# A change to a kernel

A Trainium2 kernel in Tile. Each change is traced through the code before it is run; then its result is given, and at the end why.

## The inputs

From the reference program:

~~~python
D_MODEL = 1024
BATCH = 1
SEQ = 256
DEPTH = 1
CHUNK = 64
N_META = 16
ATT_HEADS = 8
HEAD_DIM = 64
ATT_WIDTH = ATT_HEADS * HEAD_DIM
Q_BLOCK = 128
SSM_WIDTH = D_MODEL // 2
SSM_GROUP = 16
SSM_GROUPS = SSM_WIDTH // SSM_GROUP
SSM_STATE = 64
N_EXPERTS = 32
TOP_K = 4
D_EXPERT = D_MODEL
SWIGLU_LIMIT = 7.0
SWIGLU_ALPHA = 1.702
LN_EPS = 1e-5
DEEPNORM_ALPHA = (2.0 * DEPTH) ** 0.25
DEEPNORM_BETA = (8.0 * DEPTH) ** -0.25
Q_OFF = 0
K_OFF = Q_OFF + ATT_WIDTH
V_OFF = K_OFF + ATT_WIDTH
F_OFF = V_OFF + ATT_WIDTH
U_OFF = F_OFF + ATT_HEADS
GA_OFF = U_OFF + SSM_WIDTH
GB_OFF = GA_OFF + D_MODEL
IN_COLS = GB_OFF + D_MODEL
kernel_name = "hybrid_fox_s5_moe_deepnorm"
~~~

## The kernel

This version passes the check below. Parts that the changes do not touch are left out, as marked.

~~~python
import math
from contextlib import ExitStack
import concourse.bass as bass
import concourse.tile as tile
from concourse import mybir
from concourse.masks import make_identity
from concourse._compat import with_exitstack
F32 = mybir.dt.float32
F32R = mybir.dt.float32r
BF16 = mybir.dt.bfloat16
I32 = mybir.dt.int32
U32 = mybir.dt.uint32
AF = mybir.ActivationFunctionType
ALU = mybir.AluOpType
AX = mybir.AxisListType
PSUM = bass.MemoryType.PSUM
ENG = mybir.EngineType
P = 128
D = 1024
KD = D // P
SEQ = 256
NMETA = 16
T = SEQ + NMETA
NH = 8
DH = 64
NG = 32
NC_ = 16
# ... lines 28 to 34 stand in the diff
M0 = NMETA // 2
TOPK = 4
CAP = 64
EPS = 1e-5
ALPHA = 2.0 ** 0.25
MAGIC = 12582912.0
NEG = -3.0e38
V_OFF, F_OFF, U_OFF, GA_OFF, GB_OFF, IN_COLS = 1024, 1536, 1544, 2056, 3080, 4104
@with_exitstack
def hybrid_trunk_kernel(ctx: ExitStack, tc: tile.TileContext, x, meta, ln_in_g, ln_in_b, w_in, b_f,
                        w_up_a, w_up_b, w_o, a_re, a_im, log_dt, b_re, b_im, c_re, c_im, ssm_d,
                        w_glu, b_glu, ln1_g, ln1_b, w_router, b_router, w_gate, b_gate, w_up, b_up,
                        w_down, b_down, ln2_g, ln2_b, out):
    nc = tc.nc
    V, S, G, TE = nc.vector, nc.scalar, nc.gpsimd, nc.tensor
    def bc(ap, axis, n):
        a = ap.unsqueeze(axis)
        shape = list(a.shape)
        shape[axis] = n
        return a.broadcast_to(shape)
    x2 = x.rearrange("b t d -> (b t) d")
    out2 = out.rearrange("b t d -> (b t) d")
    const = ctx.enter_context(tc.tile_pool(name="const", bufs=1))
    keep = ctx.enter_context(tc.tile_pool(name="keep", bufs=1))
    wA = ctx.enter_context(tc.tile_pool(name="wA", bufs=NWA))
    front, scan, att = ExitStack(), ExitStack(), ExitStack()
    ps = front.enter_context(tc.tile_pool(name="ps", bufs=6, space=PSUM))
    fk = ctx.enter_context(tc.tile_pool(name="fk", bufs=1, side="right"))
    sp = scan.enter_context(tc.tile_pool(name="sp", bufs=1, side="right"))
    psb = scan.enter_context(tc.tile_pool(name="psb", bufs=1, space=PSUM))
    ap_ = att.enter_context(tc.tile_pool(name="ap", bufs=1, side="right"))
    order = ExitStack()
    order.enter_context(tc.manual_schedule(engines={ENG.PE, ENG.SP}))
    def pst(cols, dt=F32, rows=P):
        t = ps.tile([P, 512], F32, name="ps", tag="ps")
        return t[:rows, :cols]
    xall = ap_.tile([P, 2, D], F32, name="xall", tag="pr1")
    xt = [xall[:, i] for i in range(2)]
    mt = ap_.tile([P, D], F32, name="mt", tag="pr0")
    ident = const.tile([P, P], F32, name="ident")
    make_identity(nc, ident)
    R_ARE, R_AIM, R_L1G, R_L1B, R_L2G, R_L2B, NROW = 16, 32, 48, 56, 64, 72, 80
    R_BGLU, R_D, R_BF, NROW2 = 0, 4, 8, 9
    prow0 = sp.tile([P, P], F32, name="prow0", tag="y", bufs=1)
# ... lines 79 to 93 stand in the diff
        nc.sync.dma_start(xt[0][:, n * 512:(n + 1) * 512], x2[0:P, n * 512:(n + 1) * 512])
    nc.sync.dma_start(mt[:NMETA], meta)
# ... lines 96 to 101 stand in the diff
    nc.sync.dma_start(prow[R_L1G:R_L1G + 8], ln1_g.rearrange("l (k p) -> (l k) p", p=P))
# ... lines 103 to 134 stand in the diff
    qA = keep.tile([P, NH, SEQ], F32, name="qA", tag="gate0")
    kA = keep.tile([P, NH, T], F32, name="kA", tag="gate1")
    wrg = keep.tile([P, KD, NE], F32, name="wrg")
    rsum = keep.tile([P, 2 * NE], F32, name="rsum")
    iot = const.tile([P, CAP], F32, name="iot")
    ioe = const.tile([P, NE], F32, name="ioe")
    tri = const.tile([P, P], BF16, name="tri")
    onesb = const.tile([P, P], BF16, name="onesb")
    def rsqrt_steps(y, hv):
        r = hv.shape[0]
        ti = const.tile([P, 1], I32, name="nti", tag="nti", bufs=3)[:r]
        t = const.tile([P, 1], F32, name="nt", tag="nt", bufs=3)[:r]
# ... lines 147 to 152 left out
    def norm_steps(halves_, res, eps=EPS):
        r = halves_[0].shape[0]
        rs, nm, mv = (t_[:r] for t_ in res)
        st = const.tile([P, 2, 6], F32, name="st", tag="st", bufs=3)[:r]
        va = const.tile([P, 1], F32, name="va", tag="va", bufs=3)[:r]
        for c, h_ in enumerate(halves_):
            yield V.bn_stats(st[:, c], h_)
# ... lines 160 to 163 left out
    def norm_tiles():
        return [const.tile([P, n], F32, name=t_, tag=t_, bufs=5) for t_, n in (("rs", 1), ("nm", 1), ("mv", 2))]
    def steps(n, *gens):
        gens = list(gens)
        while gens and n != 0:
            n -= 1
            gens = [g for g in gens if next(g, None) is not None]
# ... lines 171 to 213 stand in the diff
        return S.copy(uT[:, j], project(wu, j, 0, T))
    res = [norm_tiles() for _ in range(3)]
    gens = [norm_steps([t_[:, 0:512], t_[:, 512:]], r_) for t_, r_ in zip(xt, res)]
    sq = sp.tile([NMETA, D], F32, name="sq", tag="E", bufs=2)
    with tc.manual_schedule(engines={ENG.DVE, ENG.Activation, ENG.Pool}):
        for t_ in (wfp, bz, Mz, qA, kA):
            G.memset(t_, 0.0)
        G.tensor_scalar(prow[0:16].rearrange("j (g p) -> j g p", g=2), bc(ldt, 2, NS), 1.0, 1.0,
                        op0=ALU.mult, op1=ALU.mult)
        pp = pst(16)
        TE.transpose(pp, prow0[:16], ident[:16, :16])
        S.copy(pcol0, pp)
        rs_m, nm_m, sm = (t_[:NMETA] for t_ in res[2])
        va_m = const.tile([P, 1], F32, name="va", tag="va", bufs=3)[:NMETA]
        S.activation(sq, mt[:NMETA], AF.Identity, accum_out=sm[:, 0:1])
        steps(4, gens[0])
        V.tensor_scalar_mul(nm_m, sm[:, 0:1], -1.0 / D)
        S.activation(sq, mt[:NMETA], AF.Square, bias=nm_m, accum_out=sm[:, 1:2])
        steps(4, gens[1], gens[0])
        steps(4, gens[0], gens[1])
        V.tensor_scalar(va_m, sm[:, 1:2], 0.5 / D, 0.5 * EPS, op0=ALU.mult, op1=ALU.add)
        g = rsqrt_steps(rs_m, va_m)
# ... lines 236 to 269 stand in the diff
    S.copy(pcol2[:, :NROW2], pp)
    with tc.issue_after(xn.ins):
        mark = u_tile(1)
    with tc.issue_after(mark.ins):
        for i in range(4):
            G.tensor_scalar(wfp[:, :, 32 * i:32 * i + NH], wf, 1.0, 1.0, op0=ALU.mult, op1=ALU.mult)
        G.memset(ones, 1.0)
        G.tensor_scalar(identb, ident, 1.0, 1.0, op0=ALU.mult, op1=ALU.mult)
        G.memset(cmask, 0.0)
        G.affine_select(out=cmask, in_=cmask, compare_op=ALU.is_ge, fill=NEG, base=0,
                        pattern=[[-1, P]], channel_multiplier=1)
        G.iota(iot, pattern=[[1, CAP]], base=1, channel_multiplier=0, allow_small_or_imprecise_dtypes=True)
        G.iota(ioe, pattern=[[1, NE]], base=0, channel_multiplier=0, allow_small_or_imprecise_dtypes=True)
        G.memset(tri, 1.0)
        G.affine_select(out=tri, in_=tri, compare_op=ALU.is_gt, fill=0.0, base=0,
                        pattern=[[1, P]], channel_multiplier=-1)
        G.memset(onesb, 1.0)
    def pt16(name):
        return sp.tile([P, NPAIR], F32, name=name)
    def texp(dst, src, tag):
        a, n, b = (pt16(f"{tag}{i}") for i in range(3))
        ni = sp.tile([P, NPAIR], I32, name=f"{tag}i")
        V.tensor_scalar(a, src, 88.0, -88.0, op0=ALU.min, op1=ALU.max)
# ... lines 293 to 303 left out
        V.tensor_mul(dst, b, ni.bitcast(F32))
    dt_, mag, th = pt16("dt"), pt16("mag"), pt16("th")
    texp(dt_, col(0, 16), "xa")
    V.tensor_mul(mag, col(R_ARE, 16), dt_)
    texp(mag, mag, "xb")
    V.tensor_mul(th, col(R_AIM, 16), dt_)
# ... lines 310 to 312 left out
    pw2 = sp.tile([P, NLEV], F32, name="pw2")
    for i in range(NLEV):
        G.memset(pw2[:, i:i + 1], float(2 ** i))
    def reduce_2pi(dst, src, n):
        V.tensor_scalar(n, src, 1.0 / (2 * math.pi), MAGIC, op0=ALU.mult, op1=ALU.add)
        V.tensor_scalar_add(n, n, -MAGIC)
        V.scalar_tensor_tensor(dst, n, -C1, src, op0=ALU.mult, op1=ALU.add)
        V.scalar_tensor_tensor(dst, n, -C2, dst, op0=ALU.mult, op1=ALU.add)
        V.scalar_tensor_tensor(dst, n, -C3, dst, op0=ALU.mult, op1=ALU.add)
    reduce_2pi(hf, th, nn)
    NW = NLEV * NPAIR
    aw, nw, hw, h2, sn, cs = (sp.tile([P, NW], F32, name=n, tag=t_, bufs=b_) for n, t_, b_ in
# ... lines 325 to 333 left out
        V.scalar_tensor_tensor(sn, sn, c, h2, op0=ALU.add, op1=ALU.mult)
    V.scalar_tensor_tensor(sn, sn, 1.0, hw, op0=ALU.add, op1=ALU.mult)
    V.tensor_scalar_mul(cs, h2, -1.0 / f(14))
    for c in (1.0 / f(12), -1.0 / f(10), 1.0 / f(8), -1.0 / f(6), 1.0 / f(4), -1.0 / f(2)):
        V.scalar_tensor_tensor(cs, cs, c, h2, op0=ALU.add, op1=ALU.mult)
# ... lines 339 to 345 left out
    are, aim = col(R_ARE, 16), col(R_AIM, 16)
# ... lines 347 to 383 left out
        pt = pst(512)
# ... lines 385 to 419 left out
    def scan_b(u):
        q, j0, h = u // 2, 2 * u, u % 2
        for g2 in range(2):
            r = slice(g2 * NS, (g2 + 1) * NS)
            for o in range(2):
                c0 = 32 + 64 * o + 16 * g2
                G.tensor_scalar(bz[r, :, :, c0:c0 + 16], bb[r, 2 * o:2 * o + 2, j0:j0 + 2], 1.0, 1.0,
                                op0=ALU.mult, op1=ALU.mult)
        ux = sp.tile([P, CH], F32, name="ux", tag="ux", bufs=2)
        for o in range(2):
            S.copy(ux[64 * o:64 * o + 64], uT[64 * h:64 * h + 64, q, o::2])
        bT = sp.tile([P, 2, 2, P], F32, name="bT", tag="bT", bufs=2)
        if h == 0:
            Ms[q] = pst(P)
        pt = pst(512)
        for i in range(2):
            for jj in range(2):
                c, c0 = (2 * i + jj) * P, 32 - 32 * jj
                TE.transpose(pt[:, c:c + P], bz[:, i, jj, c0:c0 + P], ident)
        S.copy(bT.rearrange("p a b n -> p (a b n)"), pt)
        for i in range(2):
            for jj in range(2):
                r, j = slice(64 * h + 32 * jj, 64 * h + 32 * jj + 32), j0 + jj
                TE.matmul(Ms[q][r, r], bz[:, i, jj, 96:128], cT[i][:, 32 * j:32 * j + 32], start=i == 0, stop=i == 1,
                          skip_group_check=True)
        if h == 1:
            for r in (slice(32 * j, 32 * j + 32) for j in range(4)):
                S.copy(Mz[r, q % 2, r], Ms[q][r, r])
            Ms[q] = Mz[:, q % 2]
        W = sp.tile([P, 2, 2, CH], F32, name="W", tag="p1", bufs=3)
        Ws[u] = W, bT, ux
    def scan_u(u):
# ... lines 452 to 457 left out
        ec, es = (bc(E[:, i, 2 * h:2 * h + 2], 2, 2) for i in range(2))
        src = pb[:, :, :2 * CH].rearrange("p j (r n) -> p j r n", r=2)
        p2 = sp.tile([P, 2, 2, CH], F32, name="p2", tag="p2", bufs=3)
        V.tensor_mul(W, src, ec)
        V.tensor_mul(p2, src, es)
        G.tensor_add(W[:, :, 0], W[:, :, 0], p2[:, :, 1])
        G.tensor_sub(W[:, :, 1], W[:, :, 1], p2[:, :, 0])
# ... lines 465 to 467 left out
                V.tensor_tensor_scan(W[:, jj, i], mg, W[:, jj, i], 0.0, ALU.mult, ALU.add)
        p2 = sp.tile([P, 2, 2, CH], F32, name="p2", tag="p2", bufs=3)
        V.tensor_mul(p2, W, es)
        V.tensor_mul(W, W, ec)
# ... lines 472 to 479 stand in the diff
            pys[q] = pst(SEQ)
        py = pys[q]
        W = Ws[u][0]
        for o in range(2):
            for i in range(2):
                for jj in range(2):
                    j, r = 2 * u + jj, 64 * h + 32 * jj
                    c_ = cT[i][:, 32 * j:32 * j + 32] if o else cL[i][:, j]
                    TE.matmul(py[r:r + 32, o * P:(o + 1) * P], c_, W[:, jj, i, M0 - 1 + o:M0 - 1 + o + P],
                              start=o == 0 and i == 0, stop=o == 1 and i == 1, skip_group_check=True)
        if h == 1:
            TE.matmul(py[:, :P], Ms[q], uT[:, q, NMETA::2], start=False, stop=True, skip_group_check=True)
            y = sp.tile([P, T], F32, name="y", tag="y", bufs=1)[:, :SEQ]
            ya = sp.tile([P, T], F32, name="ya", tag="ya", bufs=1)[:, :SEQ]
            V.scalar_tensor_tensor(y.rearrange("p (m o) -> p o m", o=2),
                                   uT[:, q, NMETA:].rearrange("p (m o) -> p o m", o=2), col2(R_D + q),
                                   py.rearrange("p (o m) -> p o m", o=2), op0=ALU.mult, op1=ALU.add)
            S.activation(ya, y, AF.Square)
            V.tensor_scalar(ya, ya, 0.044715, 1.0, op0=ALU.mult, op1=ALU.add)
# ... lines 499 to 520 stand in the diff
    V.tensor_scalar_add(fx, pt, col2(R_BF))
    V.scalar_tensor_tensor(fa, fx, -1.0, fx, op0=ALU.mult, op1=ALU.min)
    S.activation(fa, fa, AF.Exp)
    S.activation(fa, fa, AF.Ln, bias=1.0)
    V.scalar_tensor_tensor(fx, fx, 0.0, fa, op0=ALU.min, op1=ALU.subtract)
    V.tensor_tensor_scan(Ft, ones, fx, 0.0, ALU.mult, ALU.add)
    for par, (ba, b2) in enumerate(((64, 96), (0, 32))):
        with tc.issue_after(amark.ins):
            S.copy(kA[b2:b2 + NH, par::2], bc(ident[b2:b2 + NH, b2 + par:b2 + NH:2], 2, T))
            S.copy(qA[ba:ba + NH, par::2], bc(ident[ba:ba + NH, ba + par:ba + NH:2], 2, SEQ))
        S.mul(kA[ba:ba + NH, par::2], bc(Ft[ba:ba + NH], 1, 4), -1.0)
        S.copy(qA[b2:b2 + NH, par::2], bc(Ft[b2:b2 + NH, NMETA:], 1, 4))
    def k_tile(j):
        pt = project(wk, j, 0, T)
        S.copy(kA[0:64, 2 * j], pt[0:64])
        S.copy(kA[64:128, 2 * j + 1], pt[64:128])
    def q_tile(j):
        pt = project(wq, j, NMETA, T)
        S.mul(qA[0:64, 2 * j], pt[0:64], 0.125)
        S.mul(qA[64:128, 2 * j + 1], pt[64:128], 0.125)
    vT = ap_.tile([P, 4, T], F32, name="vT")
    def v_tile(j):
        S.copy(vT[:, j], project(wv, j, 0, T))
    k_tile(0)
# ... lines 545 to 550 stand in the diff
    scan_b(0)
    scan_u(0)
    scan_b(1)
    tables(1)
# ... lines 555 to 560 left out
    wg = [wslice(GA_OFF)]
    pr = [ap_.tile([P, NH, NMETA + (i + 1) * P], F32, name=f"pr{i}", tag=f"pr{i}") for i in range(2)]
    def scores(h):
        for i in range(2):
            n = NMETA + (i + 1) * P
            sc = pst(n)
            TE.matmul(sc, qA[:, h, i * P:(i + 1) * P], kA[:, h, :n], start=True, stop=False)
            TE.matmul(sc[:, n - P:], identb, cmask, start=False, stop=True)
            sm = ap_.tile([P, 3], F32, name="sm", tag="sm", bufs=4)
            V.reduce_max(sm[:, 0:1], sc, AX.X, negate=True)
            S.activation(pr[i][:, h], sc, AF.Exp, bias=sm[:, 0:1], accum_out=sm[:, 1:2])
            V.reciprocal(sm[:, 2:3], sm[:, 1:2])
            S.mul(pr[i][:, h], pr[i][:, h], sm[:, 2:3])
# ... lines 574 to 595 left out
    wg.append(wslice(GA_OFF + 512))
    vmz = ap_.tile([P, 4, P], F32, name="vmz", tag="vmz")
    G.memset(vmz, 0.0)
    for j in range(4):
        for g in range(2):
            h = 2 * j + g
            S.copy(vmz[g * 64:g * 64 + 64, j, 16 * h:16 * h + 16], vT[g * 64:g * 64 + 64, j, 0:NMETA])
    vm = ap_.tile([P, 512], F32, name="vm")
    vn = ap_.tile([P, 2, 512], F32, name="vn", tag="vn")
    for dst, src in ((vm, lambda j: vmz[:, j]), (vn[:, 0], lambda j: vT[:, j, 16:144]),
                     (vn[:, 1], lambda j: vT[:, j, 144:272])):
        pt = pst(512)
        for j in range(4):
            TE.transpose(pt[:, j * P:(j + 1) * P], src(j), ident)
        S.copy(dst, pt)
    scan_u(5)
    scan_b(6)
    pm = ap_.tile([P, SEQ], F32, name="pm")
    pt = pst(SEQ)
    for i in range(2):
        pmc = ap_.tile([P, NH, NMETA], F32, name="pmc", tag="pmc", bufs=2)
# ... lines 617 to 624 stand in the diff
        for g in range(2):
            h = 2 * j + g
            pt = pst(384)
            TE.transpose(pt[:, 0:P], pr[0][:, h, 16:144], ident)
            TE.transpose(pt[:, P:2 * P], pr[1][:, h, 16:144], ident)
            TE.transpose(pt[:, 2 * P:3 * P], pr[1][:, h, 144:272], ident)
            pT = ap_.tile([P, 384], F32, name="pT", tag="pT", bufs=4)
            S.copy(pT, pt)
            pTs.append(pT)
        TE.matmul(pa, vm[:, j * P:(j + 1) * P], pm, start=True, stop=False, skip_group_check=True)
        for g in range(2):
            h = 2 * j + g
            TE.matmul(pa[g * 64:g * 64 + 64], vn[:, 0, h * 64:h * 64 + 64], pTs[g][:, 0:256],
                      start=False, stop=False, skip_group_check=True)
        for g in range(2):
# ... lines 640 to 649 stand in the diff
    scan_b(7)
    values(3)
    att.close()
    moe = ExitStack()
    wC = moe.enter_context(tc.tile_pool(name="wC", bufs=NWC, reuse_waits="tile"))
    pools = {"wA": wA, "wC": wC, "fk": fk, "keep": keep}
# ... lines 656 to 663 stand in the diff
    def expert_load(w, e, qtr, load=True):
# ... lines 665 to 672 stand in the diff
            nc.sync.dma_start(t_, w[0, e, qtr * 256:qtr * 256 + 256].rearrange("(k p) n -> p k n", p=P))
        return t_
    def prefetch(n):
        seq = [(w, e, qtr) for e in range(2) for w in (w_gate, w_up) for qtr in range(4)]
        seq += [(w_down, e, qtr) for qtr in range(4) for e in range(2)]
        for _ in range(n):
            w, e, qtr = seq[nload[0]]
            ready[(w.tensor.name, e, qtr)] = expert_load(w, e, qtr)
    prefetch(2)
    gate = [keep.tile([P, KD, SEQ], F32, name=f"gate{i}", tag=f"gate{i}") for i in range(2)]
    def gate_tile(i, hf_, j):
        S.activation(gate[i][:, 4 * hf_ + j], project(wg[2 * i + hf_], j, NMETA, T), AF.Tanh, scale=0.5)
# ... lines 685 to 690 left out
    wua = slab(w_up_a[0], 4)
    gate_tile(0, 1, 0)
    gate_tile(0, 1, 1)
    scan_out(6)
    gate_tile(0, 1, 2)
# ... lines 696 to 711 stand in the diff
    scan_out(7)
    up_a(2)
    up_a(3)
    wg.append(wslice(GB_OFF + 512))
# ... lines 716 to 719 left out
    wB = moe.enter_context(tc.tile_pool(name="wB", bufs=NWB, reuse_waits="tile"))
    pools["wB"] = wB
    wo = []
    for i in range(4):
        t_ = wB.tile([P, 2048], F32, name="w", tag="w").rearrange("p (k n) -> p k n", n=D)
        nc.sync.dma_start(t_, w_o[0, 256 * i:256 * i + 256].rearrange("(k p) n -> p k n", p=P))
        wo.append(t_)
# ... lines 727 to 734 left out
    wg_ = slab(w_glu[0], 4)
    for j in range(4):
        gate_tile(1, 1, j)
    prefetch(NWB - 4)
# ... lines 739 to 773 stand in the diff
    posm = keep.tile([P, 2, NE], F32, name="posm")
    over = keep.tile([P, 2, NE], F32, name="over")
    norms = [None, None]
    def raw(i):
        with tc.high_priority(offset=HP):
            rs, nm, mv = res_ = norm_tiles()
            g = norm_steps(po[i], res_, EPS / ALPHA ** 2)
            for n in range(2):
                steps(1, g)
                S.copy(z1[:, i, n * 512:n * 512 + 512], po[i][n])
            steps(-1, g)
            nb = mk.tile([P, NE], F32, name="nb", tag="nb")
            V.scalar_tensor_tensor(nb, rsum[:, :NE], nm, rsum[:, NE:], op0=ALU.mult, op1=ALU.add)
        norms[i] = rs, nm, nb
    def normed(i):
        rs, nm, _ = norms[i]
        S.activation(z1[:, i, :512], z1[:, i, :512], AF.Identity, scale=rs, bias=nm)
        V.tensor_scalar(z1[:, i, 512:], z1[:, i, 512:], rs, nm, op0=ALU.mult, op1=ALU.add)
    z1T = [None, None]
    xy = keep.tile([P, 2, KD, P], F32, name="xy", tag="gate0")
    XT = xy[:, 0]
    Ysb = xy[:, 1].rearrange("p k n -> p (k n)")
    def affine(k, out_, in_):
        if k % 2:
            V.tensor_scalar(out_, in_, col(R_L1G + k), col(R_L1B + k), op0=ALU.mult, op1=ALU.add)
        else:
            S.activation(out_, in_, AF.Identity, scale=col(R_L1G + k), bias=col(R_L1B + k))
    def transposed(i):
        z1T[i] = xy[:, 1] if i else fk.tile([P, KD, P], F32, name="z1T", tag="y2T")
        for k4 in range(2):
            pt = pst(512)
            for k in range(4):
                TE.transpose(pt[:, k * P:(k + 1) * P], z1[:, i, (4 * k4 + k) * P:(4 * k4 + k + 1) * P], ident)
            S.copy(z1T[i][:, 4 * k4:4 * k4 + 4].rearrange("p k n -> p (k n)"), pt)
    def route(i):
        pl = pst(NE)
        for k in range(KD):
            TE.matmul(pl, z1T[i][:, k], wrg[:, k], start=k == 0, stop=k == KD - 1)
# ... lines 812 to 817 left out
        with tc.high_priority(offset=HP):
# ... lines 819 to 822 left out
            V.tensor_tensor(oh, bc(ioe, 1, TOPK), bc(f8[:, :TOPK], 2, NE), ALU.is_equal)
            with nc.allow_low_precision(reason="sums of zeros and ones"):
                V.tensor_reduce(maskb[:, i], oh.rearrange("p j e -> p e j"), AX.X, ALU.add)
        return m8, oh
    def positions(i):
        pq = pst(NE)
# ... lines 829 to 832 left out
    def weigh(i, m8, oh):
        wt = mk.tile([P, 8], F32, name="wt", tag="wt")
        V.tensor_scalar_mul(wt[:, 4:5], m8[:, 0:1], -1.0)
        S.activation(wt[:, 0:4], m8[:, 0:4], AF.Exp, bias=wt[:, 4:5], accum_out=wt[:, 5:6])
        V.reciprocal(wt[:, 6:7], wt[:, 5:6])
        V.tensor_scalar_mul(wt[:, 0:4], wt[:, 0:4], wt[:, 6:7])
# ... lines 839 to 853 stand in the diff
            TE.matmul(pts[k // 4][:, (k % 4) * P:(k % 4 + 1) * P], z1[:, i, k * P:(k + 1) * P],
                      sel[:, i].rearrange("p e s -> p (e s)"), start=i == 0 and k % 4 == 0, stop=i == 1,
                      skip_group_check=True)
    def select(sel, p, i0, i1):
        V.tensor_tensor(sel[:, i0:i1], iot.unsqueeze(1).unsqueeze(1).broadcast_to([P, i1 - i0, 2, CAP]),
                        bc(posm[:, i0:i1, 2 * p:2 * p + 2], 3, CAP), ALU.is_equal)
    sel0 = mk.tile([P, 2, 2, CAP], F32, name="sel0", tag="sel0", bufs=1)
# ... lines 861 to 870 stand in the diff
        elif k == 3:
            r0 = route(0)
        elif k == 5:
            positions(0)
# ... lines 875 to 881 stand in the diff
    r1 = route(1)
    positions(1)
    select(sel0, 0, 1, 2)
    gather_mm(pts0, sel0, 1)
    for k in range(KD):
# ... lines 887 to 889 left out
    pq = pst(NE)
    for i in range(2):
        TE.matmul(pq, onesb, maskb[:, i], start=i == 0, stop=i == 1)
    cnt = keep.tile([P, NE + 1], F32, name="cnt")
    cnti = keep.tile([P, NE + 1], I32, name="cnti")
    V.tensor_copy(cnt[:, 0:NE], pq)
    V.reduce_max(cnt[:, NE:NE + 1], cnt[:, 0:NE], AX.X)
    V.tensor_copy(cnti, cnt)
    front.close()
    mp = moe.enter_context(tc.tile_pool(name="mp", bufs=1, side="right", reuse_waits="tile"))
    pg = moe.enter_context(tc.tile_pool(name="pg", bufs=2, space=PSUM, reuse_waits="tile"))
    py_ = moe.enter_context(tc.tile_pool(name="py", bufs=1, space=PSUM, reuse_waits="tile"))
    px = moe.enter_context(tc.tile_pool(name="px", bufs=2, space=PSUM, reuse_waits="tile"))
    ups = fk.tile([P, 2, 512], F32, name="ups", tag="y2T")
    acc = keep.tile([P, 2, D], F32, name="acc", tag="acc")
    def broadcast(r, n):
        pt = px.tile([P, 512], F32, name="px", tag="px")
        for k in range(4):
            TE.matmul(pt[:, k * P:(k + 1) * P], col(r + 4 * n + k).broadcast_to([P, P]), ident,
                      start=k == 0, stop=k == 3, skip_group_check=True)
        return pt
    def residual():
        for n in range(2):
            ns = slice(n * 512, n * 512 + 512)
            pg_, pb_ = broadcast(R_L1G, n), broadcast(R_L1B, n)
            for i in range(2):
                a = acc[:, i, ns]
                V.scalar_tensor_tensor(a, z1[:, i, ns], ALPHA, pg_, op0=ALU.mult, op1=ALU.mult)
                V.scalar_tensor_tensor(a, pb_, ALPHA, a, op0=ALU.mult, op1=ALU.add)
    def weights(p, sel):
        V.tensor_mul(sel, sel, bc(comb[:, :, 2 * p:2 * p + 2], 3, CAP))
        pt = px.tile([P, 512], F32, name="px", tag="px")
        for i in range(2):
            TE.transpose(pt[:, i * P:(i + 1) * P], sel[:, i].rearrange("p e s -> p (e s)"), ident)
        selT = mp.tile([P, SEQ], F32, name="selT", tag="selT", bufs=2)
        S.copy(selT, pt[:, :SEQ])
        return selT
    def gather(p):
        sel = mp.tile([P, 2, 2, CAP], F32, name="sel", tag="sel", bufs=1)
        select(sel, p, 0, 2)
        if p:
# ... lines 931 to 933 left out
            for k in range(KD):
# ... lines 935 to 957 left out
    def activate(e, pgt, put):
        up = ups[:, e % 2]
        V.tensor_scalar_min(pgt, pgt, 7.0)
        S.activation(up, pgt, AF.Sigmoid, scale=1.702)
        V.tensor_mul(up, up, pgt)
        V.tensor_scalar(put, put, 7.0, -7.0, op0=ALU.min, op1=ALU.max)
        V.scalar_tensor_tensor(up, put, 1.0, up, op0=ALU.add, op1=ALU.mult)
        return up
    def act_T(up):
        pt = px.tile([P, 512], F32, name="px", tag="px")
        for j in range(4):
            TE.transpose(pt[:, j * P:(j + 1) * P], up[:, j * P:(j + 1) * P], ident)
        aT = mp.tile([P, 4, 2, CAP], F32, name="aT", tag="aT", bufs=2)
        S.copy(aT.rearrange("p j h s -> p (j h s)"), pt)
        return aT
    def down(p, aTs, between=None):
        Yp = [py_.tile([P, 512], F32, name="Yp", tag=f"Yp{n}") for n in range(2)]
        for qtr in range(4):
# ... lines 976 to 978 left out
            for k, n in ((0, 0), (0, 1), (1, 0), (1, 1)):
                half, j = qtr // 2, 2 * (qtr % 2) + k
                for g in range(2):
                    TE.matmul(Yp[n][64 * g:64 * g + 64], aTs[g][:, j, half],
                              wd[g][:, k, n * 512:n * 512 + 512],
                              start=qtr == 0 and k == 0, stop=qtr == 3 and k == 1, skip_group_check=True)
        V.tensor_copy(Ysb[:, :512], Yp[0])
        S.copy(Ysb[:, 512:], Yp[1])
    def combine(p, selT):
        for i in range(2):
            for n in range(2):
# ... lines 990 to 992 left out
                V.tensor_add(acc[:, i, ns], acc[:, i, ns], pt)
    def down_bias(i):
        pt = px.tile([P, 512], F32, name="px", tag="px")
        bs = slice(2 * NE, 3 * NE)
        TE.matmul(pt[bs, 0:P], comb[:, i], ident, start=True, stop=True)
        cbT = mp.tile([P, SEQ], F32, name="cbT", tag="sel", bufs=1)[:, :P]
        V.tensor_copy(cbT[bs], pt[bs, 0:P])
        for n in range(2):
            pt = px.tile([P, 512], F32, name="px", tag="px")
            ns = slice(n * 512, n * 512 + 512)
            TE.matmul(pt, cbT[bs], bias[bs, ns], start=True, stop=True)
            V.tensor_add(acc[:, i, ns], acc[:, i, ns], pt)
    gb2 = []
    def norm_rows():
        gb2.append(keep.tile([P, 2, D], F32, name="gb2", tag="gate1"))
        for j, r in enumerate((R_L2G, R_L2B)):
            for n in range(2):
                S.copy(gb2[0][:, j, n * 512:n * 512 + 512], broadcast(r, n))
# ... lines 1011 to 1030 left out
    for qtr in range(3):
        for g in range(2):
            e = NE - 2 + g
            ready[w_down.tensor.name, e, qtr] = expert_load(w_down, e, qtr)
    lasts = [expert_load(w_down, NE - 2 + g, 3, load=False) for g in range(2)]
    for k in range(2):
        for g in range(2):
            part_load(lasts[g], w_down, NE - 2 + g, 3, k)
            ready[w_down.tensor.name, NE - 2 + g, 3] = lasts[g]
# ... lines 1040 to 1048 stand in the diff
                TE.transpose(pt[:, i * P:(i + 1) * P], z1[:, i, k * P:(k + 1) * P], ident)
            affine(k, h1Td[:, k], pt[:, :SEQ])
# ... lines 1051 to 1069 stand in the diff
                        pts = []
                        for ws, bb_, r, tag in ((wg_e, br, 0, "pg"), (wu_e, bu, 32, "pu")):
                            pt = pg.tile([P, 512], F32, name=tag, tag=tag)
                            TE.matmul(pt, ones[r:r + 1, 0:P], bb_[:, ns], start=True, stop=False)
                            for k in range(KD):
                                TE.matmul(pt, h1Td[:, k, i * P:(i + 1) * P], ws[k // 2][:, k % 2, ns],
                                          start=False, stop=k == KD - 1)
                            pts.append(pt)
                        V.tensor_scalar_min(a, pts[0], 7.0)
                        S.activation(sg, a, AF.Sigmoid, scale=1.702)
                        V.tensor_mul(sg, sg, a)
                        V.tensor_scalar(a, pts[1], 7.0, -7.0, op0=ALU.min, op1=ALU.max)
                        V.scalar_tensor_tensor(a, a, 1.0, sg, op0=ALU.add, op1=ALU.mult)
                        pt = px.tile([P, 512], F32, name="px", tag="px")
                        for j in range(4):
# ... lines 1085 to 1091 stand in the diff
                        pt = px.tile([P, 512], F32, name="px", tag="px")
                        for k in range(KD):
                            TE.matmul(pt, aT[:, k, i * P:(i + 1) * P], wd_e[k // 2][:, k % 2, ns],
                                      start=k == 0, stop=k == KD - 1)
                        V.scalar_tensor_tensor(acc[:, i, ns], pt, over[:, i, bass.ds(e, 1)], acc[:, i, ns],
                                               op0=ALU.mult, op1=ALU.add)
    with tc.manual_schedule(engines={ENG.PE, ENG.SP, ENG.DVE, ENG.Activation, ENG.Pool}):
        fin = [[pg.tile([P, 512], F32, name=t_, tag=t_) for t_ in ("pg", "pu")] for _ in range(2)]
        def sums(i):
            for n in range(2):
                TE.matmul(fin[i][n], ident, acc[:, i, n * 512:n * 512 + 512], start=True, stop=False)
# ... lines 1103 to 1106 left out
        def store(i, ns):
            (nc.scalar if i else nc.sync).dma_start(out2[i * P:(i + 1) * P, ns], acc[:, i, ns])
        def centred(i, c0, c1):
            ns = slice(c0, c1)
            V.scalar_tensor_tensor(acc[:, i, ns], fin[i][c0 // 512][:, c0 % 512:c0 % 512 + c1 - c0], res[i][2][:, 0:1],
                                   gm[:, ns], op0=ALU.subtract, op1=ALU.mult)
        def shifted(i, c0, c1):
            ns = slice(c0, c1)
            V.scalar_tensor_tensor(acc[:, i, ns], acc[:, i, ns], res[i][0], bt_[:, ns], op0=ALU.mult, op1=ALU.add)
            store(i, ns)
        def on_pool(i, c0, c1):
            ns = slice(c0, c1)
            S.activation(acc[:, i, ns], fin[i][c0 // 512][:, c0 % 512:c0 % 512 + c1 - c0], AF.Identity,
                         scale=res[i][0], bias=res[i][1])
            G.tensor_mul(acc[:, i, ns], acc[:, i, ns], gm[:, ns])
            G.tensor_add(acc[:, i, ns], acc[:, i, ns], bt_[:, ns])
# ... lines 1123 to 1141 left out
_INS = ["x", "meta", "ln_in_g", "ln_in_b", "w_in", "b_f", "w_up_a", "w_up_b", "w_o", "ssm_a_re", "ssm_a_im",
        "ssm_log_dt", "ssm_b_re", "ssm_b_im", "ssm_c_re", "ssm_c_im", "ssm_d", "w_glu", "b_glu", "ln1_g", "ln1_b",
        "w_router", "b_router", "w_gate", "b_gate", "w_up", "b_up", "w_down", "b_down", "ln2_g", "ln2_b"]
_OUTS = [((1, 256, 1024), "float32")]
def kernel(**inputs):
# ... lines 1147 to 1153 left out
    for name in _INS:
        a = _np.ascontiguousarray(inputs[name])
        arrays[f"in_{name}_dram"] = a
        args.append(nc.dram_tensor(f"in_{name}_dram", a.shape, _mybir.dt.from_np(a.dtype), kind="ExternalInput").ap())
    for i, (shape, dtype) in enumerate(_OUTS):
        dt = _mybir.dt.from_np(_np.dtype(dtype))
        args.append(nc.dram_tensor(f"out_{i}_dram", shape, dt, kind="ExternalOutput").ap())
# ... lines 1161 to 1164 left out
~~~

## The check

Each version is built for the chip and then run in the instruction-level simulator with its race detector on. The run must end, and the outputs must be finite and agree with the reference within bounds. A version can fail by a data race, a semaphore race, a deadlock, NaN or inf, wrong values, a read of memory that it has not written, or a refusal by the build. The simulator fills memory that was never written with NaN and refuses most reads of bytes that still belong to an earlier tile. Tile gives a tile its slot at its first write; tiles of one tag take their slots in the order in which the code first writes them, while other ready work may be reordered; a deadlock over slots is found when the kernel is built.

## Change 1, to the kernel above

~~~diff
--- before.py
+++ after.py
@@ -28,7 +28,7 @@
 NS = 64
 NPAIR = NG // 2
 NE = 32
-NWA, NWB, NWC = 4, 7, 4
+NWA, NWB, NWC = 6, 7, 5
 NLEV = 9
 HP = 120
 CH = T // 2
@@ -79,15 +79,15 @@
     prow = sp.tile([P, P], F32, name="prow")
     prow2 = sp.tile([P, P], F32, name="prow2", tag="ya", bufs=1)
     ldt = sp.tile([16, 2], F32, name="ldt")
-    def slab(src, kt, parts=2):
-        n = src.shape[1] // 2
+    def slab(src, kt):
+        n = src.shape[1]
         src = src.rearrange("(k p) n -> p k n", p=P)
-        vs = []
-        for i in range(2):
-            v_ = wA.tile([P, 2048], F32, name="w", tag="w")[:, :kt * n].rearrange("p (k n) -> p k n", n=n)
-            nc.sync.dma_start(v_, src[:, :, i * n:(i + 1) * n])
-            vs.append(v_)
-        return vs
+        nk, ks = 2048 // n, []
+        for k0 in range(0, kt, nk):
+            v_ = wA.tile([P, 2048], F32, name="w", tag="w").rearrange("p (k n) -> p k n", n=n)
+            nc.sync.dma_start(v_, src[:, k0:k0 + nk])
+            ks += [v_[:, k] for k in range(nk)]
+        return ks
     def wslice(c0):
         return slab(w_in[0, :, c0:c0 + 512], KD)
     for n in range(2):
@@ -96,6 +96,7 @@
     nc.sync.dma_start(xt[1], x2[P:2 * P, :])
     nc.sync.dma_start(prow0[0:8], ln_in_g.rearrange("(k p) -> k p", p=P))
     nc.sync.dma_start(prow0[8:16], ln_in_b.rearrange("(k p) -> k p", p=P))
+    wu = wslice(U_OFF)
     nc.sync.dma_start(ldt, log_dt.rearrange("l (j g) -> (l j) g", g=2))
     nc.sync.dma_start(prow[R_ARE:R_ARE + 16], a_re.rearrange("l (j g) p -> (l j) (g p)", g=2))
     nc.sync.dma_start(prow[R_AIM:R_AIM + 16], a_im.rearrange("l (j g) p -> (l j) (g p)", g=2))
@@ -103,32 +104,28 @@
     nc.sync.dma_start(prow[R_L1B:R_L1B + 8], ln1_b.rearrange("l (k p) -> (l k) p", p=P))
     nc.sync.dma_start(prow[R_L2G:R_L2G + 8], ln2_g.rearrange("l (k p) -> (l k) p", p=P))
     nc.sync.dma_start(prow[R_L2B:R_L2B + 8], ln2_b.rearrange("l (k p) -> (l k) p", p=P))
-    wu = wslice(U_OFF)
-    wf = sp.tile([P, KD, NH], F32, name="wf")
-    nc.sync.dma_start(wf, w_in[0, :, F_OFF:U_OFF].rearrange("(k p) n -> p k n", p=P))
     G.memset(prow2[:NROW2], 0.0)
     nc.sync.dma_start(prow2[R_BGLU:R_BGLU + 4], b_glu.rearrange("l (k p) -> (l k) p", p=P))
     nc.sync.dma_start(prow2[R_D:R_D + 4], ssm_d.rearrange("l (q g) c -> (l q) (g c)", g=8))
     nc.sync.dma_start(prow2[R_BF:R_BF + 1].rearrange("o (a b) -> o a b", b=32)[:, :, :NH], bc(b_f, 1, 4))
-    bt = [ap_.tile([P, NPAIR, NC_], F32, name=f"bt{i}", tag="pT", bufs=4) for i in range(2)]
-    for t_, a in zip(bt, (b_re, b_im)):
-        nc.sync.dma_start(t_, a.rearrange("l (j g) p c -> (l g p) j c", g=2))
     ctt = ap_.tile([P, 2, 4, NS], F32, name="ctt", tag="vmz")
     ct = [ctt[:, i] for i in range(2)]
     for t_, a in zip(ct, (c_re, c_im)):
         nc.sync.dma_start(t_, a.rearrange("l (q g) c p -> (l g c) q p", g=8))
+    bt = [ap_.tile([P, NPAIR, NC_], F32, name=f"bt{i}", tag="pT", bufs=4) for i in range(2)]
+    for t_, a in zip(bt, (b_re, b_im)):
+        nc.sync.dma_start(t_, a.rearrange("l (j g) p c -> (l g p) j c", g=2))
+    wf = sp.tile([P, KD, NH], F32, name="wf")
+    nc.sync.dma_start(wf, w_in[0, :, F_OFF:U_OFF].rearrange("(k p) n -> p k n", p=P))
     wk = wslice(512)
+    wq = wslice(0)
     wr = sp.tile([P, KD, NE], F32, name="wr")
     brow = sp.tile([1, NE], F32, name="brow")
-    nc.sync.dma_start(wr, w_router[0].rearrange("(k p) n -> p k n", p=P))
-    nc.sync.dma_start(brow, b_router)
     identb = ap_.tile([P, P], BF16, name="identb")
-    identr = const.tile([P, P], F32R, name="identr")
     cmask = ap_.tile([P, P], BF16, name="cmask")
     ones = const.tile([P, T], F32, name="ones")
     warm = const.tile([P, 1], F32, name="warm")
     S.activation(warm, ident[:, 0:1], AF.Identity)
-    S.copy(identr, ident)
     wfp = ap_.tile([P, KD, P], F32, name="wfp", tag="vn")
     bz = sp.tile([P, 2, 2, 160], F32, name="bz")
     Mz = sp.tile([P, 2, P], F32, name="Mz")
@@ -171,43 +168,15 @@
     pcol0 = sp.tile([P, 16], F32, name="pcol0")
     pcol = keep.tile([P, NROW], F32, name="pcol")
     pcol2 = keep.tile([P, 16], F32, name="pcol2")
-    hTh = fk.tile([P, KD, T], F32R, name="hTh", tag="hTh")
-    hTl = fk.tile([P, KD, T], F32R, name="hTl", tag="hTl")
+    hT = fk.tile([P, KD, T], F32, name="hT", tag="hT")
     def col(r, n=1):
         return pcol[:, r:r + n]
     def col2(r, n=1):
         return pcol2[:, r:r + n]
-    def lo(eng, dst, full, hi):
-        eng.tensor_sub(dst, full, hi.bitcast(F32))
-    whs = fk.tile([P, 4, 512], F32R, name="whs", tag="whs")
-    wls = fk.tile([P, 4, 512], F32R, name="wls", tag="wls")
-    piece = [0]
-    def halves(views, w=P, low=True, hi=()):
-        out = []
-        with tc.high_priority(offset=HP):
-            for v_, eng in views:
-                nk = v_.shape[1]
-                i = piece[0] % 4
-                piece[0] += 1
-                wh, wl = (t_[:, i, :nk * w].rearrange("p (k n) -> p k n", n=w) for t_ in (whs, wls))
-                if eng in hi:
-                    V.tensor_copy(wh, v_)
-                else:
-                    S.copy(wh, v_)
-                if low:
-                    lo(eng, wl, v_, wh)
-                out += [(wh[:, k], wl[:, k]) for k in range(nk)] if low else [(wh, wl)]
-        return out
-    def mm3(pt, lh, ll, rh, rl, first, last):
-        TE.matmul(pt, lh, rh, start=first, stop=False)
-        TE.matmul(pt, lh, rl, start=False, stop=False)
-        TE.matmul(pt, ll, rh, start=False, stop=last)
     def project(w, j, n0, n1):
-        v_ = w[j // 2][:, :, (j % 2) * P:(j % 2 + 1) * P]
-        hl = halves([(v_[:, 0:4], V), (v_[:, 4:8], G)])
         pt = pst(n1 - n0)
         for k in range(KD):
-            mm3(pt, *hl[k], hTh[:, k, n0:n1], hTl[:, k, n0:n1], k == 0, k == KD - 1)
+            TE.matmul(pt, w[k][:, j * P:(j + 1) * P], hT[:, k, n0:n1], start=k == 0, stop=k == KD - 1)
         return pt
     uT = sp.tile([P, 4, T], F32, name="uT")
     def u_tile(j):
@@ -236,34 +205,25 @@
         steps(-1, gens[0], gens[1], g)
         V.tensor_mul(nm_m, nm_m, rs_m)
         xn = S.activation(xt[0], xt[0], AF.Identity, scale=res[0][0], bias=res[0][1])
-        pp = pst(NROW)
-        TE.transpose(pp, prow[:NROW], ident[:NROW, :NROW])
-        V.tensor_copy(pcol, pp)
-        w0 = halves([(wu[0][:, 0:4, 0:P], V), (wu[0][:, 4:8, 0:P], G)], low=False)
         for n in range(2):
             ns = slice(n * 512, n * 512 + 512)
             V.tensor_scalar(xt[1][:, ns], xt[1][:, ns], res[1][0], res[1][1], op0=ALU.mult, op1=ALU.add)
             G.tensor_scalar(mt[:NMETA, ns], mt[:NMETA, ns], res[2][0][:NMETA], res[2][1][:NMETA],
                             op0=ALU.mult, op1=ALU.add)
-        lo(V, w0[0][1], wu[0][:, 0:4, 0:P], w0[0][0])
-        lo(G, w0[1][1], wu[0][:, 4:8, 0:P], w0[1][0])
         for k in range(KD):
             pt = pst(T)
             ks = slice(k * P, (k + 1) * P)
             for i in range(2):
                 TE.transpose(pt[:, NMETA + i * P:NMETA + (i + 1) * P], xt[i][:, ks], ident)
             TE.transpose(pt[:, 0:NMETA], mt[:NMETA, ks], ident[:NMETA, :NMETA])
-            hf_ = sp.tile([P, T], F32, name="hf_", tag="p2", bufs=3)
-            eng = G if k in (1, 3, 5) else V
-            S.activation(hf_, pt, AF.Identity, scale=pcol0[:, k:k + 1], bias=pcol0[:, 8 + k:9 + k])
-            if eng is G:
-                G.tensor_scalar(hTh[:, k], hf_, 1.0, 1.0, op0=ALU.mult, op1=ALU.mult)
+            if k % 2:
+                V.tensor_scalar(hT[:, k], pt, pcol0[:, k:k + 1], pcol0[:, 8 + k:9 + k], op0=ALU.mult, op1=ALU.add)
             else:
-                V.tensor_copy(hTh[:, k], hf_)
-            lo(eng, hTl[:, k], hf_, hTh[:, k])
-        pt = pst(T)
-        for k in range(KD):
-            mm3(pt, *(t_[:, k % 4] for t_ in w0[k // 4]), hTh[:, k], hTl[:, k], k == 0, k == KD - 1)
+                S.activation(hT[:, k], pt, AF.Identity, scale=pcol0[:, k:k + 1], bias=pcol0[:, 8 + k:9 + k])
+        pt = project(wu, 0, 0, T)
+        pp = pst(NROW)
+        TE.transpose(pp, prow[:NROW], ident[:NROW, :NROW])
+        V.tensor_copy(pcol, pp)
         amark = S.copy(uT[:, 0], pt)
     pp = pst(NROW2)
     TE.transpose(pp, prow2[:NROW2], ident[:NROW2, :NROW2])
@@ -472,8 +432,6 @@
         G.tensor_sub(W[:, :, 0, M0 - 1:], W[:, :, 0, M0 - 1:], p2[:, :, 1, M0 - 1:])
         G.tensor_add(W[:, :, 1, M0 - 1:], W[:, :, 1, M0 - 1:], p2[:, :, 0, M0 - 1:])
     y2T = fk.tile([P, 4, SEQ], F32, name="y2T", tag="y2T", bufs=1)
-    y2hl = keep.tile([P, 2, 4, SEQ], F32R, name="y2hl", tag="acc")
-    y2h, y2l = y2hl[:, 0], y2hl[:, 1]
     def scan_out(u):
         q, h = u // 2, u % 2
         if h == 0:
@@ -499,22 +457,10 @@
             V.tensor_mul(ya, ya, y)
             S.activation(ya, ya, AF.Tanh, scale=math.sqrt(2.0 / math.pi))
             V.scalar_tensor_tensor(y2T[:, q], ya, 1.0, y, op0=ALU.add, op1=ALU.mult)
-            S.copy(y2h[:, q], y2T[:, q])
-            lo(G, y2l[:, q], y2T[:, q], y2h[:, q])
     tables(0)
     u_tile(2)
     u_tile(3)
-    wsum = sp.tile([P, 2, NE], F32, name="wsum")
-    G.tensor_mul(wrg, wr, bc(col(R_L1B, KD), 2, NE))
-    V.tensor_reduce(wsum[:, 1], wrg.rearrange("p k n -> p n k"), AX.X, ALU.add)
-    G.tensor_mul(wrg, wr, bc(col(R_L1G, KD), 2, NE))
-    V.tensor_reduce(wsum[:, 0], wrg.rearrange("p k n -> p n k"), AX.X, ALU.add)
-    V.tensor_add(wsum[0:1, 1], wsum[0:1, 1], brow)
-    pt = pst(2 * NE)
-    TE.matmul(pt, ones[:, 0:P], wsum.rearrange("p a n -> p (a n)"), start=True, stop=True)
-    S.copy(rsum, pt)
-    wq = wslice(0)
-    pt = project([wfp], 0, 0, T)
+    pt = project([wfp[:, k] for k in range(KD)], 0, 0, T)
     fx = sp.tile([P, T], F32, name="fx", tag="y", bufs=1)
     fa = sp.tile([P, T], F32, name="fa", tag="ya", bufs=1)
     Ft = ap_.tile([P, T], F32, name="Ft")
@@ -545,6 +491,8 @@
     k_tile(1)
     k_tile(2)
     wv = wslice(V_OFF)
+    nc.sync.dma_start(wr, w_router[0].rearrange("(k p) n -> p k n", p=P))
+    nc.sync.dma_start(brow, b_router)
     k_tile(3)
     q_tile(0)
     q_tile(1)
@@ -617,8 +565,8 @@
         S.copy(pmc, pr[i][:, :, 0:NMETA])
         TE.transpose(pt[:, i * P:(i + 1) * P], pmc.rearrange("p h s -> p (h s)"), ident)
     S.copy(pm, pt)
-    yahl = keep.tile([P, 2, 4, SEQ], F32R, name="yahl", tag="z1")
-    yah, yal = yahl[:, 0], yahl[:, 1]
+    ya_ = keep.tile([P, 2, 4, SEQ], F32, name="ya_", tag="z1")
+    yaT, ybT = ya_[:, 0], ya_[:, 1]
     def values(j):
         pa = pst(SEQ)
         pTs = []
@@ -640,10 +588,18 @@
             h = 2 * j + g
             TE.matmul(pa[g * 64:g * 64 + 64, P:], vn[:, 1, h * 64:h * 64 + 64], pTs[g][:, 256:384],
                       start=False, stop=True, skip_group_check=True)
-        S.mul(yah[:, j], pa, 0.5 / ALPHA)
-        V.scalar_tensor_tensor(yal[:, j], pa, 0.5 / ALPHA, yah[:, j].bitcast(F32), op0=ALU.mult, op1=ALU.subtract)
+        S.mul(yaT[:, j], pa, 0.5 / ALPHA)
     values(0)
     scan_out(4)
+    wsum = sp.tile([P, 2, NE], F32, name="wsum")
+    G.tensor_mul(wrg, wr, bc(col(R_L1B, KD), 2, NE))
+    V.tensor_reduce(wsum[:, 1], wrg.rearrange("p k n -> p n k"), AX.X, ALU.add)
+    G.tensor_mul(wrg, wr, bc(col(R_L1G, KD), 2, NE))
+    V.tensor_reduce(wsum[:, 0], wrg.rearrange("p k n -> p n k"), AX.X, ALU.add)
+    V.tensor_add(wsum[0:1, 1], wsum[0:1, 1], brow)
+    pt = pst(2 * NE)
+    TE.matmul(pt, ones[:, 0:P], wsum.rearrange("p a n -> p (a n)"), start=True, stop=True)
+    S.copy(rsum, pt)
     values(1)
     values(2)
     scan_u(6)
@@ -656,8 +612,14 @@
     ready = {}
     nload = [0]
     slots = [("wC", "w")] * NWC + [("wB", "w")] * (NWB - 4) + [("wA", "w")] * NWA + [("keep", "gate1")]
-    slots += [("wB", "w")] * 4 + [("fk", t_) for t_ in ("whs", "wls", "hTh", "hTl")]
+    slots += [("wB", "w")] * 4 + [("fk", "hT")]
     first = slots[:NWC + NWB + NWA - 3] + [("keep", "acc")] + slots[NWC + NWB + NWA - 3:]
+    def homes():
+        out = list(first)
+        while len(out) < 12 * NE:
+            out += [s_ for s_ in slots if s_ != ("keep", "gate1") or len(out) < 12 * NE - 40]
+        return out[:12 * NE]
+    home = homes()
     def part_load(t_, w, e, qtr, k):
         r = 256 * qtr + 128 * k
         nc.sync.dma_start(t_[:, k], w[0, e, r:r + 128])
@@ -665,8 +627,7 @@
         key = (w.tensor.name, e, qtr)
         if key in ready:
             return ready.pop(key)
-        n = nload[0]
-        pool, tag = first[n] if n < len(first) else slots[(n - len(first)) % len(slots)]
+        pool, tag = home[nload[0]]
         nload[0] += 1
         t_ = pools[pool].tile([P, 2048], F32, name="w", tag=tag).rearrange("p (k n) -> p k n", n=D)
         if load:
@@ -696,16 +657,13 @@
     gate_tile(0, 1, 3)
     wg.append(wslice(GB_OFF))
     prefetch(2)
-    def up(w, yh, yl, d):
-        n = w[0].shape[2] // P
-        v_ = w[d // n][:, :, (d % n) * P:(d % n + 1) * P]
-        hl = halves([(v_, G if d % 2 else V)])
+    def up(w, y, d):
         pt = pst(SEQ)
         for k in range(4):
-            mm3(pt, *hl[k], yh[:, k], yl[:, k], k == 0, k == 3)
+            TE.matmul(pt, w[k][:, d * P:(d + 1) * P], y[:, k], start=k == 0, stop=k == 3)
         return pt
     def up_a(d):
-        pt = up(wua, yah, yal, d)
+        pt = up(wua, yaT, d)
         V.scalar_tensor_tensor(gate[0][:, d], gate[0][:, d], 1.0, pt, op0=ALU.add, op1=ALU.mult)
     up_a(0)
     up_a(1)
@@ -739,35 +697,28 @@
     wub = slab(w_up_b[0], 4)
     bh = mk.tile([P, 4], F32, name="bh")
     V.tensor_scalar_mul(bh, col2(R_BGLU, 4), 0.5)
-    ybh, ybl = yah, yal
     for j in range(4):
-        pt = up(wg_, y2h, y2l, j)
+        pt = up(wg_, y2T, j)
         tg = mk.tile([P, SEQ], F32, name="tg", tag="tg")
         S.activation(tg, pt, AF.Tanh, scale=0.25, bias=bh[:, j:j + 1])
-        V.scalar_tensor_tensor(tg, tg, 1.0, y2T[:, j], op0=ALU.add, op1=ALU.mult)
-        S.copy(ybh[:, j], tg)
-        lo(V, ybl[:, j], tg, ybh[:, j])
+        V.scalar_tensor_tensor(ybT[:, j], tg, 1.0, y2T[:, j], op0=ALU.add, op1=ALU.mult)
     po = [pw.tile([P, 2, 512], F32, name="po", tag="po"), [pst(512), pst(512)]]
     po[0] = [po[0][:, n] for n in range(2)]
     for i in range(2):
         for k in range(KD):
             ts = slice(NMETA + i * P, NMETA + (i + 1) * P)
             pt = po[i][k // 4][:, (k % 4) * P:(k % 4 + 1) * P]
-            for j, h_ in enumerate((hTh, hTl)):
-                TE.matmul(pt, h_[:, k, ts], identr, start=j == 0 and k % 4 == 0, stop=False, skip_group_check=True)
+            TE.matmul(pt, hT[:, k, ts], ident, start=k % 4 == 0, stop=False, skip_group_check=True)
     bias = bp.tile([3 * NE, D], F32, name="bias")
     for j, src in enumerate((b_gate, b_up, b_down)):
         nc.sync.dma_start(bias[NE * j:NE * j + NE], src[0])
-    mTh = fk.tile([P, KD, SEQ], F32R, name="mTh", tag="hTh")
-    mTl = fk.tile([P, KD, SEQ], F32R, name="mTl", tag="hTl")
+    mT = fk.tile([P, KD, SEQ], F32, name="mT", tag="hT")
     prefetch(NWA)
     for d in range(KD):
-        pt = up(wub, ybh, ybl, d)
+        pt = up(wub, ybT, d)
         m2 = mk.tile([P, SEQ], F32, name="m2", tag="m2")
         V.scalar_tensor_tensor(m2, gate[1][:, d], 1.0, pt, op0=ALU.add, op1=ALU.mult)
-        V.scalar_tensor_tensor(m2, m2, 0.125 / ALPHA, gate[0][:, d], op0=ALU.mult, op1=ALU.add)
-        S.copy(mTh[:, d], m2)
-        lo(V, mTl[:, d], m2, mTh[:, d])
+        V.scalar_tensor_tensor(mT[:, d], m2, 0.125 / ALPHA, gate[0][:, d], op0=ALU.mult, op1=ALU.add)
     z1 = keep.tile([P, 2, D], F32, name="z1", tag="z1")
     comb = keep.tile([P, 2, NE], F32, name="comb")
     maskb = keep.tile([P, 2, NE], BF16, name="maskb")
@@ -839,15 +790,12 @@
         V.tensor_mul(oh, oh, bc(wt[:, 0:4], 2, NE))
         V.tensor_reduce(comb[:, i], oh.rearrange("p j e -> p e j"), AX.X, ALU.add)
         V.scalar_tensor_tensor(over[:, i], posm[:, i], float(CAP), comb[:, i], op0=ALU.is_gt, op1=ALU.mult)
-    def mm3_acc(pt, lh, ll, rh, rl, last):
-        TE.matmul(pt, lh, rh, start=False, stop=False, skip_group_check=True)
-        TE.matmul(pt, lh, rl, start=False, stop=False, skip_group_check=True)
-        TE.matmul(pt, ll, rh, start=False, stop=last, skip_group_check=True)
+    def output(i, k):
+        for n in range(2):
+            TE.matmul(po[i][n], mT[:, k, i * P:(i + 1) * P], wo[k // 2][:, k % 2, n * 512:n * 512 + 512],
+                      start=False, stop=k == KD - 1, skip_group_check=True)
     for k in range(KD):
-        v_ = wo[k // 2][:, k % 2].rearrange("p (a n) -> p a n", a=2)
-        hl = halves([(v_[:, 0:1], V), (v_[:, 1:2], G)], w=512)
-        for n in range(2):
-            mm3_acc(po[0][n], mTh[:, k, 0:P], mTl[:, k, 0:P], *hl[n], k == KD - 1)
+        output(0, k)
     raw(0)
     def gather_mm(pts, sel, i):
         for k in range(KD):
@@ -861,10 +809,7 @@
     pts0 = pw.tile([P, 2, 512], F32, name="po", tag="po")
     pts0 = [pts0[:, n] for n in range(2)]
     for k in range(KD):
-        v_ = wo[k // 2][:, k % 2].rearrange("p (a n) -> p a n", a=2)
-        hl = halves([(v_[:, 0:1], V), (v_[:, 1:2], G)], w=512)
-        for n in range(2):
-            mm3_acc(po[1][n], mTh[:, k, P:], mTl[:, k, P:], *hl[n], k == KD - 1)
+        output(1, k)
         if k == 1:
             transposed(0)
             normed(0)
@@ -875,7 +820,7 @@
             select(sel0, 0, 0, 1)
         elif k == 6:
             gather_mm(pts0, sel0, 0)
-    prefetch(2 + 4 + 4)
+    prefetch(NWC + 4)
     raw(1)
     transposed(1)
     normed(1)
@@ -1040,9 +985,13 @@
     order.close()
     anyc = nc.values_load(cnti[0:1, NE:NE + 1], min_val=0, max_val=SEQ)
     with tc.If(anyc > CAP):
-        def slot(pool):
-            return pool.tile([P, 2048], F32, name="w", tag="w")
-        h1Td = slot(wB).rearrange("p (k t) -> p k t", k=KD)
+        free = [s_ for s_ in slots if s_ != ("keep", "gate1")]
+        for s_ in home[-8:]:
+            free.remove(s_)
+        def slot(n):
+            pool, tag = free[n]
+            return pools[pool].tile([P, 2048], F32, name="w", tag=tag)
+        h1Td = slot(0).rearrange("p (k t) -> p k t", k=KD)
         for k in range(KD):
             pt = px.tile([P, 512], F32, name="px", tag="px")
             for i in range(2):
@@ -1051,19 +1000,19 @@
         with tc.For_i(0, NE, 1) as e:
             ce = nc.values_load(cnti[0:1, bass.ds(e, 1)], min_val=0, max_val=SEQ)
             with tc.If(ce > CAP):
-                def weights_of(w, pool):
+                def weights_of(w, n):
                     ts = []
                     for qtr in range(4):
-                        ts.append(slot(pool).rearrange("p (k n) -> p k n", n=D))
+                        ts.append(slot(n + qtr).rearrange("p (k n) -> p k n", n=D))
                         nc.sync.dma_start(ts[-1], w[0, bass.ds(e, 1), qtr * 256:qtr * 256 + 256]
                                           .rearrange("o (k p) n -> p (o k) n", p=P))
                     return ts
-                scr = slot(wC)
+                scr = slot(1)
                 a, sg, br, bu = scr[:, 0:512], scr[:, 512:1024], scr[0:1, 1024:], scr[32:33, 1024:]
                 nc.sync.dma_start(br, b_gate[0, bass.ds(e, 1), :])
                 nc.sync.dma_start(bu, b_up[0, bass.ds(e, 1), :])
-                aT = slot(wB).rearrange("p (k t) -> p k t", k=KD)
-                wg_e, wu_e = weights_of(w_gate, wB), weights_of(w_up, wA)
+                aT = slot(2).rearrange("p (k t) -> p k t", k=KD)
+                wg_e, wu_e = weights_of(w_gate, 3), weights_of(w_up, 7)
                 for i in range(2):
                     for n in range(2):
                         ns = slice(n * 512, n * 512 + 512)
@@ -1085,7 +1034,7 @@
                             TE.transpose(pt[:, j * P:(j + 1) * P], a[:, j * P:(j + 1) * P], ident)
                         V.tensor_copy(aT[:, 4 * n:4 * n + 4, i * P:(i + 1) * P],
                                       pt.rearrange("p (k t) -> p k t", k=4))
-                wd_e = weights_of(w_down, wA)
+                wd_e = weights_of(w_down, 7)
                 for i in range(2):
                     for n in range(2):
                         ns = slice(n * 512, n * 512 + 512)
~~~

### Trace

1. The diff, hunk by hunk.
 - NWA 4→6 and NWC 4→5, slots of [P,2048] F32 (8192 bytes per partition).
 - `slab` splits by K rows and returns one view per k.
 - DMA order on SP: `wu` earlier, `wq` with `wk`, `wr`/`brow` after `wv`; `bt`, `ctt`, `wf` reordered; `identr` gone.
 - `hTh/hTl/whs/wls`, `halves`, `mm3` go; one `hT` (tag "hT") and plain F32 matmuls come.
 - `pcol` transpose moves behind `project(wu, 0, 0, T)`.
 - `y2hl` (tag "acc") goes; the `wsum` block moves behind `scan_out(4)`.
 - `yahl` becomes `ya_` (tag "z1") with `yaT`, `ybT`.
 - `slots` is rewritten and `homes()` is added.
 - `up`, `po`, `mT`, `output` use single F32 operands.
 - `prefetch(2 + 4 + 4)` becomes `prefetch(NWC + 4)`.
 - The overflow path takes its slots from `free`.

2. Space. Growth: wA 2 × 8192 = 16384, wC 8192, together 24576. Removed: whs and wls 4·512·4 = 8192 each, one of the hT pair 8·272·4 = 8704, identr 512, together 25600. The net is −1024 bytes once wC is open and −9216 before. `acc` still sets its tag to 8192, `ya_` equals the old 2·4·256·4, and an expert tile of 8192 fits tag "hT" (8704). No overflow arises from the change.

3. `slab` shapes. For `wslice`, n=512 gives nk=4, k0=0 and 4: two slots, 8 views [P,512]. `w_up_a` has n=1024, nk=2: two slots, 4 views. `w_glu` is 512 wide, so one slot, 4 views. `project` reads `w[k][:, j * P:(j + 1) * P]`, j≤3; `up` reads d≤7 in 1024 columns and j≤3 in 512. The `wfp` call passes `[wfp[:, k] for k in range(KD)]`, 128 columns, j=0. All indices stay inside.

4. wA rotation with six slots: wu 2, wk 2, wq 2; wv reuses wu; wg[0] reuses wk; wg[1] reuses wq; wua reuses wv; GB_OFF reuses wg[0]; GB_OFF+512 reuses wg[1]. Does SP, kept in code order, wait for something behind itself? `u_tile(3)` and `k_tile(3)` stand before the wv and wg[0] loads respectively. The last q tiles are left out; a PE read of wq depends on no later load, so it can run even if SP stands, as long as no read of a later load stands before it in PE's order. wg_ and wub take slots of wua and GB_OFF. No up_a call is printed after wg_, and a PE read of wua would not need a later SP load anyway. No cycle.

5. Early order. Pool's `prow[0:16]` operation needs `ldt`, now behind wu on SP; the wu slots are fresh, so SP does not stop there. `prow2` DMAs wait only for a memset. PE runs eight transposes groups, then `project(wu,...)`, then the prow transpose; DVE's `tensor_copy(pcol, pp)` follows the odd hT writes, ACT's `uT` copy follows the even ones. At k=0 ACT writes hT[:,0], at k=1 DVE, at k=7 DVE: all eight planes of T=272 columns are written before the project reads them. Columns 0:16 come from mt, 16:272 from the two x tiles. The PSUM reads are on ACT and DVE, none on Pool. Clear.

6. Moved `wsum`. Who writes `wr` and `brow`? The DMAs behind `wv`, before `values(0)` in code, so Tile records both reads after the writes. `ones` and `pcol` are earlier too. PSUM slots at that point: `pys[2]` and `Ms[3]` may be held, leaving four of six; the `pt` of rsum is freed by `S.copy(rsum, pt)`. `rsum` is read only in `raw`. No missing producer.

7. `ya_` halves. yaT is written by `S.mul(yaT[:, j], pa, 0.5 / ALPHA)` for j=0..3, and ybT by the stt from tg and y2T for j=0..3 before `up(wub, ybT, d)`. They no longer share bytes. z1 takes the tag at `raw(0)`, after PE has consumed ybT to form mT. y2T, now a PE operand, is released before z1T's first write by the tracked dependency. Scales are the old ones: 0.25 in tanh, 0.125/ALPHA in mT.

8. `po` accumulation. `start=k % 4 == 0` is the first matmul into each 512-column bank; the Trainium skill's PSUM page says it clears the bank's bits over the written quadrants, and later matmuls without it overwrite clear columns. So k=1..3 land in cleared columns, k=4 opens the second bank. `output(i,k)` then adds with start False through k=7, stop at 7. Each bank receives its start once, before any add. mT reuses hT's only buffer: its first write waits for the last `po` matmul, and no hT read follows in the printed code.

9. Expert slots. slots = 5 wC + 3 wB + 6 wA + gate1 + 4 wB + hT = 20. `slots[:15]` ends at gate1, then acc: first has 21 entries. Printed prefetches: 2+2+3 = 7 (wC five, wB two); NWA=6 gives index 7 wB and 8–12 wA; nine more give 13 wA, 14 gate1, 15 acc, 16–19 wB, 20 hT, 21 wC. seq has 24 entries, so 22 are legal.

10. Can these block? Index 12 needs a wub slot, freed by `up(wub,...)` later in code; PE there needs only already loaded wub. Index 21 needs the slot of expert 0's first gate quarter. SP then stands until expert 0's matmul; `bias`, wo and all eight gate/up quarters of expert 0 (indices 0–7) are issued earlier, so PE reaches it. Acc at index 15 is w_up, expert 1, quarter 3, formerly quarter 0. The place of the `residual()` call is left out; a call after expert 1's up stage suffices, and no printed line places it inside those quarters.

11. `homes()`. Cycles start at 21, 41, ..., 341; the comprehension sees the length at the cycle start, so 341 < 344 keeps gate1, last at 355. The cycle at 361 omits it. Formerly its last index was 372, so `gb2` finds the tag free sooner. The list reaches 384 and is cut there, enough for 32·12 loads.

12. Overflow. Indices 376–383 are wB×3, hT, wC×4. Removing them from 19 leaves wC×1, wA×6, wB×4 = 11. h1Td takes wC; scr, aT and four gate quarters take exactly six wA; up takes wB 7–10, then down repeats 7–10 after the up matmuls. Highest index is 10. No seventh wA tile is live at once, and h1Td lives in a pool the loop does not write.

13. The last two tiles (`load=False`) are indices 382 and 383, both wC. `part_load` first writes g=0, then g=1 at k=0, the order of their tile() calls. Consistent.

14. Weighing: no certain fault appears. The riskiest new access is the index 21 load, which makes SP stand on expert 0; it closes because `prefetch(2)` onward has issued indices 0–7 first. What stays open is the position of the acc reuse in left-out lines. F32 matmuls replace the split products, so values should agree. A pass is forecast.

Verdict before the run: it passes the check (chance of passing: 82 in 100).

### Result

The version deadlocked.

~~~text
DeadlockException: Deadlock detected!
Tile w_5839 (needed by I-5766, BassTileConditionalBlock from kernel.py::987) is waiting for a slot of tag 'w' (without tag= or offset=, a tile's tag is its name) of pool 'wB' (bufs=7); only 1 of that tag's slots is held (by w_5737), but this control-flow block can't start until as many are free as its body uses.
If the tiles on a line above must be live at the same time, raise bufs= for their tag or give some of them another tag.
  line 1110, in kernel: with _tile.TileContext(nc, schedule_with_timeline_sim=True) as tc:
~~~

## Trying a fix

The message is about `with tc.If(anyc > CAP):` (line 987): it cannot start while `w_5737` holds one of `wB`'s 7 slots, so its body is charged more than six. Step 12 counted `free` rightly (wC, wA×6, wB×4) but took the repeated indices 7–10 as four slots. `weights_of(w_up, 7)` and `weights_of(w_down, 7)` make eight `wB` tiles, probably charged as all 7 slots. `home[-8:]` keeps three `wB` slots for the last down quarters, likely read after the block; `w_5737` is likely one of these. The old body took six `wB` tiles and repeated only in `wA`, of which nothing was kept back. The repair keeps `wB` at four tiles and puts the repeat in `wA`. Ordering `free` as wC, wB, wA does both without altering the main rotation.

~~~diff
--- before.py
+++ after.py
@@ -989,4 +989,5 @@
         for s_ in home[-8:]:
             free.remove(s_)
+        free.sort(key=lambda s_: s_[0], reverse=True)
         def slot(n):
             pool, tag = free[n]
~~~

`h1Td` keeps wC; `scr`, `aT` and two gate quarters take four wB tiles, and 4 + 3 reserved = 7. wA gets two gate, four up and four down tiles: ten over six slots, the down tiles waiting only for gate and up reads. Indices 369–374, the last in wA, are gate and up loads, likely read before the block. The main risk is a different charge for the repeat in wA, though the old body had eight tiles over four slots there. Chance of passing: 85 in 100.

The patched version passed the check.

The run confirms that ordering `free` as wC, wB, wA lets the block be scheduled; the patched version was not run on a chip. The patch cures the fault, and the main rotation and its prefetches stay as change 1 set them. Its down tiles, now in wA, wait for gate and up reads. The last pair's down loads are printed directly before `order.close()`, and no read of them is printed between them and the block or in it, so in the code their reads come after the block; the call that makes these reads is left out. Why the message counts one holder where three slots are set aside stays open.

## Why change 1 failed

The deciding rule comes from the message: where its body uses no tile of a tag that already holds a slot, a conditional block starts only when that tag has as many free slots as the tiles that its body requests, capped at bufs. `slot` fixes a pool and a tag, not one buffer, so a repeated index is a new request. The body asked wB for eight tiles, and with one of seven slots held it still could not start, so it was charged all seven; four tiles for the indices 7–10 would have fitted in the six free ones. Before change 1, the pools that had slots set aside for the last down tiles and also served the body (one slot in wB, three in wC) served no index twice, and the repeat fell on wA, where none was set aside.

On a chip. The build stops while the instructions are being ordered, so no program exists and nothing reaches a chip.

The trace in hindsight. Step 12 went wrong. It saw that "down repeats 7–10 after the up matmuls", then tested whether "No seventh wA tile is live at once" and where h1Td lives, but never counted wB. It assumed that repeating an index reuses the same slots, although it had itself listed three wB entries among the eight removed.

A conditional block is scheduled as one unit, so tiles held around it had to be set against everything that its body may take. Step 10 looked for blocked loads but did not visit the block. Step 14 ranked the index 21 load as the riskiest; the patched version keeps that load and passes.

To carry over. When a change re-plans which pool tags a conditional block takes, count per tag every tile that the body uses, repeated requests included and capped at bufs, and add the tiles kept live across the block that the body does not use; the sum must not exceed bufs. A list of reserved entries protects a slot only if all requests of its tag, repeats included, fit beside the tiles held outside.
